# A change to a kernel

A Trainium2 kernel in raw Bass. Each change is traced through the code before it is run; then its result is given, and at the end why.

## The inputs

From the reference program:

~~~python
D_MODEL = 1024
BATCH = 1
SEQ = 512
DEPTH = 2
DEC_BATCH = 1
DEC_SEQ = 64
PAST_LEN = 256
CHUNK = 64
Q_BLOCK = 128
H_A = 8
HD_A = 64
W_A = H_A * HD_A
H_B = 8
HD_B = 64
W_B = H_B * HD_B
H_IDX = 8
D_IDX = 64
MAX_SELECT = 256
N_BUCKETS = 32
MAX_DISTANCE = 128
LN_EPS = 1e-5
ALPHA = (2 * DEPTH) ** 0.25
BETA = (8 * DEPTH) ** -0.25
SB_SCALE = HD_A ** -0.5
ATT_SCALE = HD_B ** -0.5
SPLIT_SIZES = (W_A, W_A, W_A, W_A, W_B, HD_B, HD_B, W_B, H_IDX * D_IDX, D_IDX, H_IDX, D_MODEL, D_MODEL)
D_IN = 4 * W_A + 2 * W_B + 2 * HD_B + H_IDX * D_IDX + D_IDX + H_IDX + 2 * D_MODEL
kernel_name = 'stickbreak_dsa_hybrid_stream_step'
_drawn_inputs = setup_inputs
def setup_inputs(seed: int = 0) -> dict:
    key = jax.random.key(seed)
    ks = jax.random.split(key, 18)
    nrm = jax.random.normal
    f32 = jnp.float32
    col_scale = jnp.concatenate([jnp.full((n,), s, f32) for n, s in zip(
        SPLIT_SIZES, (1.0, 1.0, BETA, 1.0, 1.0, 1.0, BETA, 1.0, 1.0, 1.0, 1.0, 1.0, 1.0))])
    return {
        'x_prompt': nrm(ks[0], (BATCH, SEQ, D_MODEL), f32),
        'x_sample': nrm(ks[1], (DEC_BATCH, DEC_SEQ, D_MODEL), f32),
        'cache_sb_k': nrm(ks[2], (DEPTH, DEC_BATCH, PAST_LEN, H_A, HD_A), f32),
        'cache_sb_v': BETA * nrm(ks[3], (DEPTH, DEC_BATCH, PAST_LEN, H_A, HD_A), f32),
        'cache_dsa_k': nrm(ks[4], (DEPTH, DEC_BATCH, PAST_LEN, HD_B), f32),
        'cache_dsa_v': BETA * nrm(ks[5], (DEPTH, DEC_BATCH, PAST_LEN, HD_B), f32),
        'cache_idx_k': nrm(ks[6], (DEPTH, DEC_BATCH, PAST_LEN, D_IDX), f32),
        'ln_in_g': 1.0 + 0.02 * nrm(ks[7], (D_MODEL,), f32),
        'ln_in_b': 0.02 * nrm(ks[8], (D_MODEL,), f32),
        'w_in': nrm(ks[9], (DEPTH, D_MODEL, D_IN), f32) * (D_MODEL ** -0.5) * col_scale,
        'b_in': 0.02 * nrm(ks[10], (DEPTH, D_IN), f32),
        'w_proj_a': nrm(ks[11], (DEPTH, W_A, D_MODEL), f32) * (W_A ** -0.5),
        'w_proj_b': nrm(ks[12], (DEPTH, W_B, D_MODEL), f32) * (W_B ** -0.5),
        'w_out': nrm(ks[13], (DEPTH, D_MODEL, D_MODEL), f32) * (D_MODEL ** -0.5) * BETA,
        'ln_g': 1.0 + 0.02 * nrm(ks[14], (DEPTH, D_MODEL), f32),
        'ln_b': 0.02 * nrm(ks[15], (DEPTH, D_MODEL), f32),
        'rel_bias': 0.2 * nrm(ks[16], (N_BUCKETS, H_B), f32),
    }
def setup_inputs(seed=0):
    import zlib
    import numpy as np
    out = dict(_drawn_inputs(seed))
    spreads = {}
    factors = {'cache_sb_k': 8.0,
     'cache_sb_v': 8.0,
     'cache_dsa_k': 5.506,
     'cache_dsa_v': 4.447,
     'cache_idx_k': 4.958,
     'ln_in_g': 2.79,
     'ln_in_b': 2.923,
     'w_proj_b': 3.886,
     'rel_bias': 8.0}
    for name, (base, spread) in spreads.items():
        noise = np.random.default_rng([zlib.crc32(name.encode()), seed]).standard_normal(out[name].shape)
        drawn = base * np.exp(spread * noise) if base else spread * noise
        out[name] = __import__('jax').numpy.asarray(drawn.astype(out[name].dtype))
    for name, factor in factors.items():
        out[name] = (out[name] * factor).astype(out[name].dtype)
    return out
~~~

## The kernel

This version passes the check below. Parts that the changes do not touch are left out, as marked.

~~~python
import numpy as np
import concourse.bass as bass
from concourse import mybir
from contextlib import ExitStack
D = 1024
DEPTH = 2
SEQ = 512
DEC = 64
PAST = 256
TOK = DEC + SEQ
KEYS = PAST + TOK
NH = 8
# ... lines 13 to 16 left out
ALPHA = (2 * DEPTH) ** 0.25
# ... lines 18 to 22 left out
HALF = TOK // 2
# ... lines 24 to 40 left out
UNITS = ([("KI", 0)] + [("QI", m) for m in range(4)] + [("KV", 0)]
# ... lines 42 to 45 left out
U = {x: n for n, x in enumerate(UNITS)}
N_WO = U[("WO", 0)]
N_G = U[("GB", 0)]
# ... lines 49 to 54 left out
assert NC % 2 == 0 and NU % 2 == 0
FIRST_UNIT = [sum(c[2] for c in CHUNKS[:n]) for n in range(NC + 1)]
DMAS = [2 if c[0] == "PR" else 1 for c in CHUNKS]
SLOT_DMAS = [sum(DMAS[n] for n in range(s, NC, 2)) for s in range(2)]
# ... lines 59 to 65 stand in the diff
NG = GROUP[-1] + 2
assert NG % 2 == 0
SUMS = ("A21+A22", "S1-A11", "A12-S2", "A11-A21")
# ... lines 69 to 75 stand in the diff
QUARTERS += [("WO", q, i) for q in range(4) for i in range(2)]
# ... lines 77 to 95 stand in the diff
def groups_through(u):
    return GROUP[u] + (2 if UNITS[u][0] == "PR" else 1)
def act_evacs(u):
    return sum(1 for k, _ in UNITS[:u] if k not in ("PR", "GA", "GB"))
N_EV = act_evacs(N_WO)
BIAS_COL = {"QA": 0, "KA": 4, "VA": 8, "GA": 12, "QB": 16, "KV": 20, "GB": 21, "QI": 25, "KI": 29, "RA": 30, "RB": 38}
NBIAS = 46
TILES = [(128 * i, 128) for i in range(4)] + [(SEQ, DEC)]
# ... lines 104 to 118 left out
    at = sum(128 * (j + 1) for j in range(i))
# ... lines 120 to 129 left out
A_UNITS = 8
Y_ORDER = [4, 5, 6, 7, 0, 1, 2, 3]
# ... lines 132 to 139 left out
def build(nc, A, outs):
# ... lines 141 to 147 left out
    with ctx:
        def sb(name, shape, dt):
            return ctx.enter_context(nc.sbuf_tensor(name, shape, dt))
        def sem(name):
            return ctx.enter_context(nc.semaphore(name))
# ... lines 153 to 158 left out
        xT_hi = sb("xT_hi", [128, K8, TOK], f32r)
# ... lines 160 to 163 left out
        qy = sb("qy", [128, 8, TOK], f32)
# ... lines 165 to 169 left out
        before = sb("before", [128, 640], bf16)
# ... lines 171 to 197 left out
        with ExitStack() as layout:
            layout.enter_context(nc.sbuf_tensor("below_keys", [128, PAIRS * SEQ + PAIRS * 2 * DEC + PAIRS * KEYS + 7 * W], f32))
            kb_hi, kb_lo, ki_hi, ki_lo = (layout.enter_context(nc.sbuf_tensor(n, [128, KEYS], f32r))
                                          for n in ("kb_hi", "kb_lo", "ki_hi", "ki_lo"))
        with ExitStack() as layout:
            wo_hi = layout.enter_context(nc.sbuf_tensor("wo_hi", [128, 4, 1024], f32r))
# ... lines 204 to 211 stand in the diff
            n = int(np.prod(shape))
            assert at + n <= REGION, (at, n)
            v = attn[:, at:at + n]
            if len(shape) == 2:
# ... lines 216 to 253 left out
        ps = ctx.enter_context(nc.psum_tensor("ps", [128, 8, 512], f32))
# ... lines 255 to 287 left out
        s_grp = sem("dense_group_done")
        s_ev = sem("dense_evacuated")
# ... lines 290 to 338 left out
        s_ylo_v = sem("last_y_low_parts_by_vector")
        s_ylo = sem("y_lo_ready")
        s_mul = sem("merge_step")
        s_mhi = sem("merged_hi_ready")
        s_mlo = sem("merged_lo_ready")
        s_qhi_w = sem("weight_quarter_hi_ready")
        s_qlo_w = sem("weight_quarter_lo_ready")
        s_qdone = sem("weight_quarter_used")
        s_whi = sem("second_w_out_hi_ready")
        s_wlo = sem("second_w_out_lo_ready")
        s_wsum = sem("weight_sums_ready")
        s_tf = sem("token_sum_steps")
        s_th = sem("token_sum_hi_ready")
        s_st = sem("block_products_combined")
# ... lines 353 to 358 stand in the diff
        s_spare = sem("sqrt_table_loaded")
        s_rstd = sem("rstd_ready")
        s_scaled = sem("x_times_g")
# ... lines 362 to 387 left out
        def unit_views(u):
            kind, _ = UNITS[u]
            c = CHUNK_OF[u]
            at = u - FIRST_UNIT[c]
            k8 = raw[c % 2][:, :].rearrange("p (k c) -> p k c", k=8)
# ... lines 393 to 399 stand in the diff
                src = k8[:, :, 128 * at:128 * at + cols]
                dst = [x[u % 2][:, :].rearrange("p (k c) -> p k c", k=8)[:, :, 0:cols] for x in (w_hi, w_lo)]
            return src, dst[0], dst[1]
        t3 = stage[:, :, :].rearrange("p a n -> p (a n)")[:, 0:4 * HALF].rearrange("p (k n) -> p k n", k=4)
        t24 = x_nat[:, :, :].rearrange("p a n -> p (a n)")[:, 12 * HALF:16 * HALF].rearrange("p (k n) -> p k n", k=4)
# ... lines 405 to 410 left out
        def quarter_views(Q):
            kind, n, i = QUARTERS[Q]
            cols = slice(512 * (Q % 2), 512 * (Q % 2) + 512)
            hi, lo = (x[Q % 4 // 2][:, cols] for x in (w_hi, w_lo))
# ... lines 415 to 417 left out
            hi, lo = (x.rearrange("p (k c) -> p k c", k=4) for x in (hi, lo))
# ... lines 419 to 424 left out
        def sig_slot(kind, m):
            return (4 if (m // 2) % 2 else 0) + (2 if kind == "RB" else 0) + m % 2
        def y_row(i):
            return 4 + i if i < 4 else i - 4
        def y_head(act, L, i):
            if i == Y_ORDER[0]:
                act.wait_ge(s_va_st, L * 32 + 32)
            act.wait_ge(s_gate, L * 8 + Y_ORDER.index(i) + 1)
# ... lines 433 to 503 left out
        def _(pe):
            mm = nc.tensor.matmul
# ... lines 506 to 531 left out
            def x_transpose(L, t):
                t0, n = TILES[t]
                for kk in range(2):
# ... lines 535 to 538 left out
                    elif L:
                        pe.wait_ge(s_res, (L - 1) * 10 + i + 1)
# ... lines 541 to 545 left out
            for L in range(DEPTH):
                def wait_evacuated(g):
                    if g >= 2:
                        u = max(n for n in range(T0) if GROUP[n] <= g - 2)
                        if UNITS[u][0] == "PR":
                            pe.wait_ge(s_mul, L * 16 + 2 * UNITS[u][1] + g - 2 - GROUP[u] + 1)
                        else:
                            pe.wait_ge(s_ev, L * N_EV + act_evacs(u) + (UNITS[u][0] not in ("GA", "GB")))
                def product(g, stationary, moving, rows_out, bank=None):
                    n = len(stationary)
                    for half in range(2):
                        out = ps[0:rows_out, (2 * (g % 2) if bank is None else bank) + half, 0:HALF]
                        for k in range(n):
                            (ah, al), (bh, bl) = stationary[k], moving[k]
                            for i, (a, b) in enumerate(((ah, bh), (ah, bl), (al, bh))):
                                last = mm(out, a, b[:, HALF * half:HALF * (half + 1)],
                                          start=(k == 0 and i == 0), stop=(k == n - 1 and i == 2))
                    last.then_inc(s_grp, 1)
                def dense(u):
                    kind, m = UNITS[u]
                    pe.wait_ge(s_lo, L * T0 + u + 2)
                    _, hi, lo = unit_views(u)
                    st = [(hi[:, k, :], lo[:, k, :]) for k in range(8)]
                    if kind == "PR":
# ... lines 570 to 581 stand in the diff
                            for i, (a, b) in enumerate(((hi, xT_hi), (hi, xT_lo), (lo, xT_hi))):
                                last = mm(out, a[:, k, :], b[:, k, QI_AT:TOK], start=(k == 0 and i == 0),
                                          stop=(k == 7 and i == 2))
                        last.then_inc(s_grp, 1)
                        return
                    mv = [(xT_hi[:, k, :], xT_lo[:, k, :]) for k in range(8)]
                    product(GROUP[u], st, mv, HD + NH if kind == "KI" else 128)
                def front(u, half):
                    if half == 0:
                        pe.wait_ge(s_lo, L * T0 + u + 2)
# ... lines 592 to 594 left out
                    if L:
                        pe.wait_ge(s_res, L * 10 - (2 if u == 0 else 0))
                    _, hi, lo = unit_views(u)
# ... lines 598 to 605 left out
                    if half:
                        last.then_inc(s_grp, 1)
# ... lines 608 to 622 left out
                pe.wait_ge(s_ev, L * N_EV + 1)
# ... lines 624 to 658 left out
                def dense_with_scores(u, s):
# ... lines 660 to 662 left out
                    _, hi, lo = unit_views(u)
# ... lines 664 to 744 left out
                def qa_group(n, ks):
# ... lines 746 to 755 left out
                    _, hi, lo = unit_views(u)
# ... lines 757 to 781 left out
                def stick_transpose(p):
# ... lines 783 to 789 left out
                    for hh in range(2):
                        for i, at, nk in A_TILES[c]:
                            for b in range(i + 1):
                                src = (256 if c == 2 else 512) * hh + at + 128 * b
                                bank, dst = (2, src) if c == 2 else (2 + hh, at + 128 * b)
# ... lines 795 to 825 left out
                def dense_half(n):
                    u = N_G + n // 2
                    if n % 2 == 0:
                        pe.wait_ge(s_lo, L * T0 + u + 2)
# ... lines 830 to 833 left out
                    _, hi, lo = unit_views(u)
# ... lines 835 to 839 left out
                    last.then_inc(s_grp if n % 2 else s_gd, 1)
                pe.wait_ge(s_ev, L * N_EV + act_evacs(N_QA))
# ... lines 842 to 869 left out
                stick_values(NP - 1)
                for u in range(N_G + A_UNITS, T0):
                    dense(u)
# ... lines 873 to 879 stand in the diff
                        pe.wait_ge(s_mul, L * 16 + 2 * n + i // 2 + 1)
                    elif i == 0:
                        pe.wait_ge(s_c11, L * N_PAIR + pair_of(kind, n) + 1)
                    else:
                        pe.wait_ge(s_st, L * 7 * N_PAIR + 7 * pair_of(kind, n) + (0, 2, 6, 4, 5, 7)[i])
                first, second = slice(0, 4), slice(4, 8)
# ... lines 886 to 890 left out
                def quarter_product(Q, out, moving, go_on=False):
                    pe.wait_ge(s_qlo_w, L * NQ + Q + 1)
                    _, hi, lo = quarter_views(Q)
                    bh, bl = moving
                    for k in range(4):
                        for i, (a, b) in enumerate(((hi, bh), (hi, bl), (lo, bh))):
                            last = mm(out, a[:, k, :], b[:, k, :], start=(k == 0 and i == 0 and not go_on),
                                      stop=(k == 3 and i == 2), skip_group_check=True)
                    return last
                def pair_products(kind, J):
                    for i in range(7):
                        if i == 2:
# ... lines 903 to 911 stand in the diff
                def merge_products(m):
                    for i in range(2):
                        for half in range(2):
                            cols = slice(HALF * half, HALF * half + HALF)
                            bank_free("PR", m, 2 * i + half)
# ... lines 917 to 923 stand in the diff
                    merge_products(2 * J + 1)
                def out_products(u, t, bank, first, last_k):
# ... lines 926 to 938 stand in the diff
                    pe.wait_ge(s_mlo, L * 8 + 2 * q + 2)
                    for t in range(5):
                        if q == 0 and t % 2 == 0:
                            pe.wait_ge(s_mul, L * 16 + 13 + t // 2)
                        last = out_products(N_WO + q, t, (4, 5, 6, 7, 0)[t], q == 0, q == 3)
                        if q == 3:
                            last.then_inc(s_wo, 1)
                for t in range(5):
                    if t < 2:
                        pe.wait_ge(s_mul, L * 16 + 16)
                    elif t >= 3:
                        pe.wait_ge(s_res, L * 10 + 3 + t)
# ... lines 951 to 958 left out
        def _(act):
            act_f = nc.scalar.activation
            def head_of(L, u):
# ... lines 962 to 967 left out
                elif u < T0:
                    act.wait_ge(s_grp, L * NG + groups_through(u - 2))
                else:
                    act.wait_ge(s_qdone, L * N_USED + Q_WO)
                src, hi, _ = unit_views(u)
                act_f(hi, src, ACT.Copy).then_inc(s_hi if u < T0 else s_whi, 1)
# ... lines 974 to 1048 left out
            for L in range(DEPTH):
                def head(u):
                    head_of(L, u)
                def evacuate(u):
# ... lines 1053 to 1057 left out
                    bank = 2 * (g % 2)
# ... lines 1059 to 1157 left out
                def token_major(j):
# ... lines 1159 to 1161 left out
                    if kind == "KV":
                        dst = kv_nat[:, 0:5, :]
                    elif kind == "KA":
                        dst = stage[:, m % 2, :].rearrange("p (t n) -> p t n", t=5)
# ... lines 1166 to 1169 left out
                    else:
                        if m == 0:
                            act.wait_ge(s_acc, L * NH * N_IDX + NH * N_IDX)
                        dst = v_a[:, 0:5, 128 * m:128 * m + 128]
# ... lines 1174 to 1267 left out
                def quarter_head(Q):
                    kind, n, i = QUARTERS[Q]
                    c = CHUNK_OF[U[(kind, 2 * n if kind in ("RA", "RB") else n)]]
                    if i == 0 and (kind in ("RA", "RB") or n % 2 == 0):
                        act.wait_ge(s_arr[c % 2], L * 16 * SLOT_DMAS[c % 2] + 16 * arrived_at(c))
                    if kind in ("RA", "RB") and ST_LEFT[i][0] == "S":
                        made = (1, 2, 4, 3)[int(ST_LEFT[i][1]) - 1]
                        act.wait_ge(s_wsum, L * 4 * N_PAIR + 4 * pair_of(kind, n) + made)
                    if Q < 4:
                        act.wait_ge(s_grp, L * NG + groups_through(T0 - 2 + Q // 2))
                    else:
                        act.wait_ge(s_qdone, L * N_USED + Q - 3)
                    src, hi, _ = quarter_views(Q)
                    act_f(hi, src, ACT.Copy).then_inc(s_qhi_w, 1)
                def token_sum_hi(dst, src, made):
                    act.wait_ge(s_tf, L * 14 + made)
                    act_f(dst, src, ACT.Copy).then_inc(s_th, 1)
                def merged_hi(m):
                    act.wait_ge(s_pr, L * 8 + m + 1)
                    act_f(late_m_hi[:, m, :], qy[:, sig_slot("RA", m), :], ACT.Copy).then_inc(s_mhi, 1)
                def pair_sigmoids(kind, J, next_quarters):
                    P = pair_of(kind, J)
                    q0 = L * N_USED + QAT[(kind, J, 0)]
                    slot = [qy[:, sig_slot(kind, 2 * J + n), :] for n in range(2)]
# ... lines 1292 to 1302 stand in the diff
                        quarter_head(next_quarters[i])
                        if i == 4:
                            act.wait_ge(s_st, L * 7 * N_PAIR + 7 * P + 4)
                            act_f(slot[0][:, HALF:TOK], slot[0][:, HALF:TOK], ACT.Sigmoid,
                                  bias=bias[:, col[0]:col[0] + 1]).then_inc(s_ev, 1)
                    act.wait_ge(s_st, L * 7 * N_PAIR + 7 * P + 7)
                    act_f(slot[1], slot[1], ACT.Sigmoid, bias=bias[:, col[1]:col[1] + 1]).then_inc(s_ev, 1)
                for n, u in enumerate(range(N_G + A_UNITS, N_G + A_UNITS + 3)):
                    evacuate(u)
# ... lines 1312 to 1331 stand in the diff
                    for m in (2 * J, 2 * J + 1):
                        q = QAT[("PR", m, 0)]
                        quarter_head(q + 4)
                        quarter_head(q + 5)
                        merged_hi(m)
# ... lines 1337 to 1344 left out
        def _(dve):
# ... lines 1346 to 1350 left out
            v.memset(x_nat[DEC:128, 4, :], 0.0).then_inc(s_const_b, 1)
            def layer_norm(L, t):
# ... lines 1353 to 1357 left out
                v.scalar_tensor_tensor(row, row, mean_var[:, t, 0:1], gb[:, 0, :], ALU.subtract,
                                       ALU.mult).then_inc(s_scaled, 1)
# ... lines 1360 to 1363 left out
                for half, signal in ((slice(0, 512), s_x0), (slice(512, D), s_x)):
                    v.scalar_tensor_tensor(x_nat[:, t, half], x_nat[:, t, half], rstd[:, t:t + 1], gb[:, 1, half],
                                           ALU.mult, ALU.add).then_inc(signal, 1)
            def x_rest(L, t):
                t0, n = TILES[t]
                for kk in range(2):
# ... lines 1370 to 1372 left out
                    v.tensor_tensor(xT_lo[:, 4 * kk:4 * kk + 4, t0:t0 + n],
                                    ps[:, 4 + i % 4, 0:4 * n].rearrange("p (k n) -> p k n", k=4), hi,
                                    ALU.subtract).then_inc(s_xlo, 1)
# ... lines 1376 to 1388 left out
            def first_x_rest(i):
                dve.wait_ge(s_xhi, i + 1)
                src, hi = first_views(i)
                if i < 8:
                    pair, b = divmod(i, 4)
                    lo = xT_lo[:, 2 * b:2 * b + 2, 256 * pair:256 * pair + 256]
                else:
                    lo = xT_lo[:, 4 * (i - 8):4 * (i - 8) + 4, SEQ:TOK]
# ... lines 1397 to 1407 left out
            def first_rest(u):
                dve.wait_ge(s_hi, u + 1)
                src, hi, lo = unit_views(u)
# ... lines 1411 to 1435 left out
            for L in range(DEPTH):
# ... lines 1437 to 1562 left out
                def mask_z(p):
# ... lines 1564 to 1572 left out
                    def both(a):
# ... lines 1574 to 1595 left out
                def gate_half(n):
# ... lines 1597 to 1599 left out
                    if n % 2:
                        dve.wait_ge(s_grp, L * NG + groups_through(N_G + n // 2))
# ... lines 1602 to 1606 left out
                    v.tensor_scalar(gate[:, i, HALF * (n % 2):HALF * (n % 2) + HALF], ps[:, 4 + n % 2, 0:HALF],
                                    bias[:, col:col + 1], None, ALU.add).then_inc(s_gh, 1)
                def ya_out(m):
                    dve.wait_ge(s_av, L * NP + A_CHUNKS * m + A_CHUNKS)
                    v.tensor_copy(qy[:, 4 + m, SEQ:TOK], ps[:, 7, 0:DEC]).then_inc(s_ya, 1)
                    v.tensor_copy(qy[:, 4 + m, 0:SEQ], ps[:, 6, :]).then_inc(s_ya, 1)
                b11, b12 = ([x[:, 0:4, HALF * n:HALF * n + HALF].bitcast(f32) for x in (xT_hi, xT_lo)] for n in range(2))
                b21, b22 = ([x[:, 4:8, HALF * n:HALF * n + HALF].bitcast(f32) for x in (xT_hi, xT_lo)] for n in range(2))
                def token_sum_step(n, out, in0, in1, op):
                    dve.wait_ge(s_tf, L * 14 + n)
                    v.tensor_tensor(out, in0, in1, op).then_inc(s_tf, 1)
                def token_sum_early(n):
                    if n == 0:
                        dve.wait_ge(s_ki_st, L * 32 + 32)
                        dve.wait_ge(s_kv_st, L * 64 + 64)
                        token_sum_step(0, t1[:, :, :], b12[0], b11[0], ALU.subtract)
                    elif n == 1:
                        token_sum_step(1, t1[:, :, :], t1[:, :, :], b12[1], ALU.add)
                    elif n == 2:
                        token_sum_step(2, t1[:, :, :], t1[:, :, :], b11[1], ALU.subtract)
                    elif n == 3:
                        for slot in range(2):
                            dve.wait_ge(s_ka_st[slot], L * 64 + 64)
                        token_sum_step(3, t3, b22[0], b12[0], ALU.subtract)
                    elif n == 4:
                        token_sum_step(4, t3, t3, b22[1], ALU.add)
                    elif n == 5:
                        token_sum_step(5, t3, t3, b12[1], ALU.subtract)
                def token_sums_late():
                    token_sum_step(6, t24, b22[0], t1[:, :, :], ALU.subtract)
                    token_sum_step(7, t24, t24, b22[1], ALU.add)
                    dve.wait_ge(s_th, L * 4 + 1)
                    token_sum_step(8, t1_lo[:, :, :], t1[:, :, :], t1_hi[:, :, :].bitcast(f32), ALU.subtract)
                    dve.wait_ge(s_th, L * 4 + 2)
                    token_sum_step(9, t3_lo[:, :, :], t3, t3_hi[:, :, :].bitcast(f32), ALU.subtract)
# ... lines 1642 to 1647 stand in the diff
                def weight_sums(kind, J, steps):
                    P = pair_of(kind, J)
                    c = CHUNK_OF[U[(kind, 2 * J)]]
                    a11, a12, a21, a22 = (weight_block(J, kind, n) for n in ("A11", "A12", "A21", "A22"))
                    s1, s2, s3, s4 = (weight_sum(n) for n in range(4))
                    done = L * 4 * N_PAIR + 4 * P
                    if 0 in steps:
                        dve.wait_ge(s_arr[c % 2], L * 16 * SLOT_DMAS[c % 2] + 16 * arrived_at(c))
                        if P:
                            dve.wait_ge(s_qlo_w, L * NQ + quarter_of_pair(P - 1) + 4)
                        v.tensor_tensor(s1, a21, a22, ALU.add).then_inc(s_wsum, 1)
                        dve.wait_ge(s_wsum, done + 1)
                        v.tensor_tensor(s2, s1, a11, ALU.subtract).then_inc(s_wsum, 1)
                    if 1 in steps:
                        if P:
                            dve.wait_ge(s_qlo_w, L * NQ + quarter_of_pair(P - 1) + 6)
                        dve.wait_ge(s_wsum, done + 2)
                        v.tensor_tensor(s4, a12, s2, ALU.subtract).then_inc(s_wsum, 1)
                        v.tensor_tensor(s3, a11, a21, ALU.subtract).then_inc(s_wsum, 1)
                def combine(kind, J, steps):
                    P = pair_of(kind, J)
                    at = L * 7 * N_PAIR + 7 * P
                    q0 = L * N_USED + QAT[(kind, J, 0)]
                    one, two = (qy[:, sig_slot(kind, 2 * J + n), :] for n in range(2))
                    acc, c22, c12 = two[:, 0:HALF], two[:, HALF:TOK], one[:, HALF:TOK]
# ... lines 1673 to 1683 stand in the diff
                        dve.wait_ge(s_st, at + 1)
                        v.tensor_tensor(acc, acc, bank(1), ALU.add).then_inc(s_st, 1)
                    if 1 in steps:
                        dve.wait_ge(s_qdone, q0 + 4)
                        dve.wait_ge(s_st, at + 2)
                        v.tensor_tensor(c12, acc, bank(3), ALU.add).then_inc(s_st, 1)
                        dve.wait_ge(s_qdone, q0 + 5)
                        dve.wait_ge(s_st, at + 3)
                        v.tensor_tensor(c12, c12, bank(4), ALU.add).then_inc(s_st, 1)
                    if 2 in steps:
                        dve.wait_ge(s_qdone, q0 + 6)
                        v.tensor_tensor(acc, acc, bank(5), ALU.add).then_inc(s_st, 1)
                        dve.wait_ge(s_st, at + 5)
                        v.tensor_tensor(c22, acc, bank(3), ALU.add).then_inc(s_st, 1)
                        dve.wait_ge(s_qdone, q0 + 7)
                        v.tensor_tensor(acc, acc, bank(6), ALU.add).then_inc(s_st, 1)
# ... lines 1700 to 1724 left out
                gate_half(0)
                sum_later(1)
                for p in range(A_LAG, NP + A_LAG + 1):
                    if p < NP:
# ... lines 1729 to 1736 stand in the diff
                        sum_later(p - 1)
                dve.wait_ge(s_ya, L * 2 * PAIRS + 2 * PAIRS)
                for n, i in enumerate(Y_ORDER):
# ... lines 1740 to 1753 stand in the diff
                    for t in range(5):
                        row = x_nat[:, t, :]
                        v.tensor_tensor(row, row, gain_in, ALU.mult).then_inc(s_x_in, 1)
                    for t in range(5):
                        row = x_nat[:, t, :]
                        dve.wait_ge(s_x_in, t + 1)
                        v.tensor_tensor(row, row, shift_in, ALU.add).then_inc(s_x_in, 1)
                    dve.wait_ge(s_x_in, 10)
                def merge(m):
# ... lines 1763 to 1771 stand in the diff
                        sg = qy[:, sig_slot(kind, m), :].rearrange("p (a n) -> p a n", a=2)
                        v.tensor_tensor(sg, sg, ps[:, bank:bank + 2, 0:HALF], ALU.mult).then_inc(s_mul, 1)
# ... lines 1774 to 1785 stand in the diff
                    weight_sums("RB", J, (1,))
                    combine("RA", J, (2,))
                    combine("RB", J, (0, 1, 2))
                    merge(2 * J)
# ... lines 1790 to 1794 left out
                dve.wait_ge(s_back, L * 16 + 16)
                def residual(j, t):
                    nt = TILES[t][1]
                    n = 5 * j + t
# ... lines 1799 to 1805 stand in the diff
                    residual(0, t)
                dve.wait_ge(s_gb, L * 32 + 32)
                for t in range(6):
# ... lines 1809 to 1814 left out
        def _(pool):
            g = nc.gpsimd
            pool.sem_inc(s_lo, 1)
            for L in range(DEPTH):
                def rest(u):
                    pool.wait_ge(s_hi, L * T0 + u + 1)
                    src, hi, lo = unit_views(u)
                    half = lo.shape[1] // 2
                    g.tensor_tensor(lo[:, 0:half, :], src[:, 0:half, :], hi[:, 0:half, :].bitcast(f32), ALU.subtract)
                    g.tensor_tensor(lo[:, half:, :], src[:, half:, :], hi[:, half:, :].bitcast(f32),
                                    ALU.subtract).then_inc(s_lo, 1)
                if L:
                    rest(0)
                pool.wait_ge(s_lo, L * T0 + 2)
# ... lines 1829 to 1842 left out
                def softmax_query_lo(u):
                    m = UNITS[u][1]
                    pool.wait_ge(s_qhi, L * 8 + 4 + m + 1)
                    g.tensor_tensor(q_lo[:, m, :], qy[:, 4 + m, :], q_hi[:, m, :].bitcast(f32), ALU.subtract).then_inc(s_qblo, 1)
# ... lines 1847 to 1870 left out
                def masked_bias(s):
# ... lines 1872 to 1886 left out
                    g.tensor_tensor(mb[:, far:nk], mask[0:n, mk + far:mk + nk], bn, ALU.add).then_inc(s_mb, 1)
# ... lines 1888 to 1903 left out
                def log_weight(p):
# ... lines 1905 to 1907 left out
                    g.tensor_tensor(z, z, sp_slot[p % 3][:, 0:w], ALU.subtract).then_inc(s_lw, 1)
                rest(N_QA + 5)
                for p in range(NP):
                    log_weight(p)
                    for n in HALVES_AT.get(p + 1, []):
                        if n % 2:
                            rest(N_G + 2 + n // 2)
                for n in range(6, A_UNITS):
                    rest(N_G + 2 + n)
                def y_rest(i):
# ... lines 1918 to 1943 stand in the diff
                    for m in (2 * J, 2 * J + 1):
                        q = QAT[("PR", m, 0)]
                        if L == 0 and m == 6:
                            pool.wait_ge(s_qdone, q)
# ... lines 1948 to 1952 left out
                pool.wait_ge(s_mlo, L * 8 + 8)
# ... lines 1954 to 1957 left out
                for u in range(N_WO + 4, NU):
                    pool.wait_ge(s_whi, L * 4 + u - N_WO - 3)
                    src, hi, lo = unit_views(u)
                    g.tensor_tensor(lo[:, 0, :], src[:, 0, :], hi[:, 0, :].bitcast(f32), ALU.subtract)
                    g.tensor_tensor(lo[:, 1, :], src[:, 1, :], hi[:, 1, :].bitcast(f32), ALU.subtract).then_inc(s_wlo, 1)
# ... lines 1963 to 2002 left out
~~~

## The check

Each version is built for the chip and then run in the instruction-level simulator with its race detector on. The run must end, and the outputs must be finite and agree with the reference within bounds. A version can fail by a data race, a semaphore race, a deadlock, NaN or inf, wrong values, a read of memory that it has not written, or a refusal by the build. The simulator fills memory that was never written with NaN and refuses most reads of bytes that still belong to an earlier tile.

## Change 1, to the kernel above

~~~diff
--- before.py
+++ after.py
@@ -59,7 +59,8 @@
 CHUNK_OF = [n for n, c in enumerate(CHUNKS) for _ in range(c[2])]
 def arrived_at(c):
     return sum(DMAS[n] for n in range(c % 2, c + 1, 2))
-T0 = U[("RA", 2)]
+J0 = 2
+T0 = U[("RA", 2 * J0)]
 GROUP = []
 for _k, _m in UNITS[:T0]:
     GROUP.append(GROUP[-1] + (2 if UNITS[len(GROUP) - 1][0] == "PR" else 1) if GROUP else 0)
@@ -69,7 +70,7 @@
 ST_LEFT = ("A11", "S2", "A12", "S1", "S4", "S3", "A22")
 ST_BANK = (0, 1, 0, 2, 3, 4, 5)
 QUARTERS = []
-for _J in range(1, 4):
+for _J in range(J0, 4):
     QUARTERS += [(k, _J, i) for k in ("RA", "RB") for i in range(7)]
     QUARTERS += [("PR", m, i) for m in (2 * _J, 2 * _J + 1) for i in range(2)]
 Q_WO = len(QUARTERS)
@@ -77,19 +78,19 @@
 NQ = len(QUARTERS)
 N_USED = NQ - 2
 QAT = {x: n for n, x in enumerate(QUARTERS)}
-N_PAIR = 6
-TOKEN_SUM_AT = {13: (0,), 14: (1, 2), 15: (3,)}
+N_PAIR = 2 * (4 - J0)
+PR_BANK = (0, 4, 4, 0)
 def pair_of(kind, J):
-    return 2 * (J - 1) + (kind == "RB")
+    return 2 * (J - J0) + (kind == "RB")
 def quarter_of_pair(P):
-    return QAT[(("RA", "RB")[P % 2], P // 2 + 1, 0)]
+    return QAT[(("RA", "RB")[P % 2], P // 2 + J0, 0)]
 BANK_USES = []
-for _J in range(1, 4):
+for _J in range(J0, 4):
     BANK_USES += [(k, _J, i) for k in ("RA", "RB") for i in range(6)]
     BANK_USES += [("PR", m, 2 * i + h) for m in (2 * _J, 2 * _J + 1) for i in range(2) for h in range(2)]
 BANK_AT = {x: n for n, x in enumerate(BANK_USES)}
 def tail_bank(kind, n, i):
-    return BANK_AT[(kind, n, i)] % 8
+    return (BANK_AT[(kind, n, i)] + 4) % 8
 def quarters_through(c):
     kind, n, _ = CHUNKS[c]
     return QAT[(kind, n, 6)] + 1 if kind in ("RA", "RB") else QAT[(kind, 2 * n + 1, 1)] + 1
@@ -204,8 +205,10 @@
             wo_lo = layout.enter_context(nc.sbuf_tensor("wo_lo", [128, 4, 1024], f32r))
         late_y_hi = sb("late_y_hi", [128, 8, TOK], f32r)
         late_y_lo = sb("late_y_lo", [128, 8, TOK], f32r)
-        late_m_hi = sb("late_m_hi", [128, 8, TOK], f32r)
-        late_m_lo = sb("late_m_lo", [128, 8, TOK], f32r)
+        late_m = sb("late_m", [128, 8, 2 * TOK], f32r)
+        late_m_hi = late_m[:, :, 0:TOK]
+        late_m_both = late_m[:, :, SEQ:TOK + DEC]
+        late_m_lo = late_m[:, :, TOK + DEC:2 * TOK]
         t2_hi = sb("t2_hi", [128, 4, HALF], f32r)
         sb("above_late", [128, REGION - 4 * 8 * TOK - 4 * HALF], f32)
         def view(at, *shape):
@@ -353,6 +356,7 @@
         s_c11 = sem("first_block_out_of_psum")
         s_wo = sem("w_out_tile_done")
         s_res = sem("residual_added")
+        s_res_hi = sem("sample_residual_high_parts_added")
         s_bnst = sem("bn_stats_ready")
         s_mv = sem("mean_var_ready")
         s_std = sem("std_ready")
@@ -393,7 +397,7 @@
             if kind == "WO":
                 src = raw[c % 2][:, :].rearrange("p (k c) -> p k c", k=4)[:, 2 * at:2 * at + 2, :]
                 j, q = divmod(u - N_WO, 4)
-                dst = [(y[:, q, :] if j else x[(q + 1) % 2][:, :]).rearrange("p (k c) -> p k c", k=2)
+                dst = [(y[:, q, :] if j else x[(q + Q_WO // 2) % 2][:, :]).rearrange("p (k c) -> p k c", k=2)
                        for x, y in ((w_hi, wo_hi), (w_lo, wo_lo))]
             else:
                 cols = HD + NH if kind == "KI" else 128
@@ -570,12 +574,19 @@
                         for i in range(2):
                             if m == 0:
                                 wait_evacuated(GROUP[u] + i)
+                            elif m == 2:
+                                pe.wait_ge(s_mul, L * 16 + 3 + i)
+                            elif m == 3:
+                                pe.wait_ge(s_ev, L * N_EV + act_evacs(U[("RB", 2 + i)]) + 1)
                             pe.wait_ge(s_ylo, L * 6 + 6)
                             pe.wait_ge(s_ylo_v, L * 2 + 2)
                             mv = [(late_y_hi[:, 4 * i + k, :], late_y_lo[:, 4 * i + k, :]) for k in range(4)]
-                            product(GROUP[u] + i, st[4 * i:4 * i + 4], mv, 128, 4 * m + 2 * i)
+                            product(GROUP[u] + i, st[4 * i:4 * i + 4], mv, 128, PR_BANK[m] + 2 * i)
                         return
-                    wait_evacuated(GROUP[u])
+                    if kind == "RA" and m >= 2:
+                        pe.wait_ge(s_mul, L * 16 + m - 1)
+                    else:
+                        wait_evacuated(GROUP[u])
                     if kind == "QI":
                         out = ps[:, 2 * (GROUP[u] % 2), 0:TOK - QI_AT]
                         for k in range(8):
@@ -873,7 +884,7 @@
                 def bank_free(kind, n, i):
                     at = BANK_AT[(kind, n, i)]
                     if at < 8:
-                        pe.wait_ge(s_mul, L * 16 + at // 2 + 1)
+                        pe.wait_ge(s_mul, L * 16 + 4 * J0 - 4 + at // 2 + 1)
                         return
                     kind, n, i = BANK_USES[at - 8]
                     if kind == "PR":
@@ -903,9 +914,9 @@
                             pe.wait_ge(s_st, L * 7 * N_PAIR + 7 * pair_of(kind, J) + 1)
                         else:
                             bank_free(kind, J, ST_BANK[i])
-                        if J == 1 and kind == "RA" and i == 1:
+                        if J == J0 and kind == "RA" and i == 1:
                             pe.wait_ge(s_tf, L * 14 + 11)
-                        if J == 1 and kind == "RA" and i == 6:
+                        if J == J0 and kind == "RA" and i == 6:
                             pe.wait_ge(s_tf, L * 14 + 14)
                         quarter_product(QAT[(kind, J, i)], ps[:, tail_bank(kind, J, ST_BANK[i]), 0:HALF], ST_RIGHT[i],
                                         i == 2).then_inc(s_qdone, 1)
@@ -917,7 +928,7 @@
                             last = quarter_product(QAT[("PR", m, i)], ps[:, tail_bank("PR", m, 2 * i + half), 0:HALF],
                                                    (late_y_hi[:, 4 * i:4 * i + 4, cols], late_y_lo[:, 4 * i:4 * i + 4, cols]))
                         last.then_inc(s_qdone, 1)
-                for J in range(1, 4):
+                for J in range(J0, 4):
                     pair_products("RA", J)
                     pair_products("RB", J)
                     merge_products(2 * J)
@@ -926,13 +937,21 @@
                     t0, nt = TILES[t]
                     _, hi, lo = unit_views(u)
                     q = (u - N_WO) % 4
+                    if t == 4:
+                        for k in range(2):
+                            both = late_m_both[:, 2 * q + k, :]
+                            for i, b in enumerate((hi, lo)):
+                                last = mm(ps[:, bank, :], both, b[:, k, :],
+                                          start=(first and k == 0 and i == 0), stop=(last_k and k == 1 and i == 1),
+                                          skip_group_check=True)
+                            if u < N_WO + 3:
+                                last.then_inc(s_qdone, 1)
+                        return last
                     for k in range(2):
                         for i, (a, b) in enumerate(((late_m_hi, hi), (late_m_hi, lo), (late_m_lo, hi))):
                             last = mm(ps[0:nt, bank, :], a[:, 2 * q + k, t0:t0 + nt], b[:, k, :],
                                       start=(first and k == 0 and i == 0), stop=(last_k and k == 1 and i == 2),
                                       skip_group_check=True)
-                        if t == 4 and u < N_WO + 3:
-                            last.then_inc(s_qdone, 1)
                     return last
                 for q in range(4):
                     pe.wait_ge(s_qlo_w, L * NQ + Q_WO + 2 * q + 2)
@@ -1292,11 +1311,7 @@
                     col = [BIAS_COL[kind] + 2 * J + n for n in range(2)]
                     for i in range(7):
                         if i == 2:
-                            if J == 1:
-                                act.wait_ge(s_ylo, L * 6 + 6)
-                                act.wait_ge(s_ylo_v, L * 2 + 2)
-                            else:
-                                act.wait_ge(s_mlo, L * 8 + 2 * J - 2)
+                            act.wait_ge(s_mlo, L * 8 + 2 * J - 2)
                             act.wait_ge(s_qdone, q0 + 3)
                             act_f(slot[0][:, 0:HALF], ps[:, tail_bank(kind, J, 0), 0:HALF], ACT.Sigmoid,
                                   bias=bias[:, col[0]:col[0] + 1]).then_inc(s_c11, 1)
@@ -1312,20 +1327,27 @@
                     head(u + 2)
                     y_head(act, L, Y_ORDER[2 * n + 2])
                     y_head(act, L, Y_ORDER[2 * n + 3])
-                    if n == 1:
+                for u in range(N_G + A_UNITS + 3, T0):
+                    kind, m = UNITS[u]
+                    if kind != "PR":
+                        evacuate(u)
+                    if u + 2 < T0:
+                        head(u + 2)
+                    else:
+                        quarter_head(2 * (m % 2))
+                        quarter_head(2 * (m % 2) + 1)
+                    if kind == "PR":
+                        merged_hi(m)
+                    if (kind, m) == ("RA", 2):
                         act.wait_ge(s_gate, L * 8 + 8)
                         token_sum_hi(t1_hi[:, :, :], t1[:, :, :], 3)
+                    if (kind, m) == ("RA", 3):
                         token_sum_hi(t3_hi[:, :, :], t3, 6)
+                    if (kind, m) == ("RB", 2):
                         token_sum_hi(t2_hi[:, :, :], t24, 8)
-                evacuate(T0 - 3)
-                head(T0 - 1)
-                act.wait_ge(s_grp, L * NG + groups_through(T0 - 3))
-                token_sum_hi(xT_hi[:, 0:4, HALF:TOK], t24, 13)
-                for m in range(2):
-                    quarter_head(2 * m)
-                    quarter_head(2 * m + 1)
-                    merged_hi(m)
-                for J in range(1, 4):
+                    if (kind, m) == ("RB", 3):
+                        token_sum_hi(xT_hi[:, 0:4, HALF:TOK], t24, 13)
+                for J in range(J0, 4):
                     q = QAT[("RA", J, 0)]
                     pair_sigmoids("RA", J, range(q + 4, q + 11))
                     pair_sigmoids("RB", J, range(q + 11, q + 18))
@@ -1642,6 +1664,7 @@
                     dve.wait_ge(s_th, L * 4 + 3)
                     token_sum_step(10, t2_lo[:, :, :], t24, t2_hi[:, :, :].bitcast(f32), ALU.subtract)
                     token_sum_step(11, t24, b21[0], t24, ALU.subtract)
+                    token_sum_step(12, t24, t24, b21[1], ALU.add)
                 def last_token_sum_lo():
                     dve.wait_ge(s_th, L * 4 + 4)
                     token_sum_step(13, t4_lo[:, :, :], t24, b12[0], ALU.subtract)
@@ -1673,11 +1696,7 @@
                     def bank(i):
                         return ps[:, tail_bank(kind, J, ST_BANK[i]), 0:HALF]
                     if 0 in steps:
-                        if J == 1:
-                            dve.wait_ge(s_ylo, L * 6 + 6)
-                            dve.wait_ge(s_ylo_v, L * 2 + 2)
-                        else:
-                            dve.wait_ge(s_mlo, L * 8 + 2 * J - 2)
+                        dve.wait_ge(s_mlo, L * 8 + 2 * J - 2)
                         dve.wait_ge(s_qdone, q0 + 1)
                         v.tensor_copy(acc, bank(0)).then_inc(s_st, 1)
                         dve.wait_ge(s_qdone, q0 + 2)
@@ -1729,8 +1748,6 @@
                         mask_z(p)
                     for n in HALVES_AT[p - 1]:
                         gate_half(n)
-                        for step in TOKEN_SUM_AT.get(n, ()):
-                            token_sum_early(step)
                     if p > A_LAG and (p - A_LAG) % A_CHUNKS == 0:
                         ya_out((p - A_LAG) // A_CHUNKS - 1)
                     if p <= NP:
@@ -1740,14 +1757,12 @@
                     dve.wait_ge(s_silu, L * A_UNITS + n + 1)
                     y = qy[:, y_row(i), :]
                     v.tensor_tensor(y, y, gate[:, i, :], ALU.mult).then_inc(s_gate, 1)
-                token_sum_early(4)
-                token_sum_early(5)
-                token_sums_late()
+                for n in range(3):
+                    token_sum_early(n)
                 for n, i in enumerate(Y_ORDER[6:]):
                     dve.wait_ge(s_yhi, L * 8 + 7 + n)
                     v.tensor_tensor(late_y_lo[:, i, :], qy[:, y_row(i), :], late_y_hi[:, i, :].bitcast(f32),
                                     ALU.subtract).then_inc(s_ylo_v, 1)
-                token_sum_step(12, t24, t24, b21[1], ALU.add)
                 def scale_and_shift_x():
                     dve.wait_ge(s_back, 16)
                     dve.wait_ge(s_gb_in, 32)
@@ -1763,9 +1778,9 @@
                     u = U[("PR", m)]
                     dve.wait_ge(s_ev, L * N_EV + act_evacs(u))
                     for i, kind in enumerate(("RA", "RB")):
-                        if m < 2:
+                        if u < T0:
                             dve.wait_ge(s_grp, L * NG + GROUP[u] + i + 1)
-                            bank = 4 * m + 2 * i
+                            bank = PR_BANK[m] + 2 * i
                         else:
                             dve.wait_ge(s_qdone, L * N_USED + QAT[("PR", m, i)] + 1)
                             bank = tail_bank("PR", m, 2 * i)
@@ -1774,12 +1789,18 @@
                     dve.wait_ge(s_mul, L * 16 + 2 * m + 2)
                     a, b = qy[:, sig_slot("RA", m), :], qy[:, sig_slot("RB", m), :]
                     v.tensor_tensor(a, a, b, ALU.add).then_inc(s_pr, 1)
-                weight_sums("RA", 1, (0,))
+                token_sum_early(3)
                 merge(0)
-                weight_sums("RA", 1, (1,))
+                token_sum_early(4)
+                merge(1)
+                token_sum_early(5)
+                token_sums_late()
+                weight_sums("RA", J0, (0,))
+                merge(2)
+                weight_sums("RA", J0, (1,))
                 last_token_sum_lo()
-                merge(1)
-                for J in range(1, 4):
+                merge(3)
+                for J in range(J0, 4):
                     combine("RA", J, (0,))
                     weight_sums("RB", J, (0,))
                     combine("RA", J, (1,))
@@ -1799,7 +1820,13 @@
                     dve.wait_ge(s_wo, L * 10 + n + 1)
                     xs = x_nat[0:nt, t, 512 * j:512 * j + 512]
                     bank = ((4, 5, 6, 7, 0), (1, 2, 3, 1, 2))[j][t]
-                    v.scalar_tensor_tensor(xs, xs, ALPHA, ps[0:nt, bank, :], ALU.mult, ALU.add).then_inc(s_res, 1)
+                    if t < 4:
+                        v.scalar_tensor_tensor(xs, xs, ALPHA, ps[:, bank, :], ALU.mult, ALU.add).then_inc(s_res, 1)
+                    else:
+                        v.scalar_tensor_tensor(xs, xs, ALPHA, ps[0:nt, bank, :], ALU.mult,
+                                               ALU.add).then_inc(s_res_hi, 1)
+                        dve.wait_ge(s_res_hi, L * 2 + j + 1)
+                        v.tensor_tensor(xs, xs, ps[nt:2 * nt, bank, :], ALU.add).then_inc(s_res, 1)
                     dve.wait_ge(s_res, L * 10 + n + 1)
                     v.bn_stats(stats[:, t, 6 * j:6 * j + 6], x_nat[:, t, 512 * j:512 * j + 512]).then_inc(s_bnst, 1)
                 for t in range(5):
@@ -1918,26 +1945,31 @@
                     pool.wait_ge(s_yhi, L * 8 + Y_ORDER.index(i) + 1)
                     g.tensor_tensor(late_y_lo[:, i, :], qy[:, y_row(i), :], late_y_hi[:, i, :].bitcast(f32),
                                     ALU.subtract).then_inc(s_ylo, 1)
-                for n in range(4):
-                    if n < 3:
-                        y_rest(Y_ORDER[2 * n])
-                        y_rest(Y_ORDER[2 * n + 1])
-                    if n < 3:
-                        rest(N_G + A_UNITS + 2 + n)
+                for n in range(3):
+                    y_rest(Y_ORDER[2 * n])
+                    y_rest(Y_ORDER[2 * n + 1])
+                    rest(N_G + A_UNITS + 2 + n)
                 def quarter_rest(Q):
                     pool.wait_ge(s_qhi_w, L * NQ + Q + 1)
                     src, hi, lo = quarter_views(Q)
                     g.tensor_tensor(lo, src, hi.bitcast(f32), ALU.subtract).then_inc(s_qlo_w, 1)
                 def merged_rest(m):
                     pool.wait_ge(s_mhi, L * 8 + m + 1)
-                    g.tensor_tensor(late_m_lo[:, m, :], qy[:, sig_slot("RA", m), :],
-                                    late_m_hi[:, m, :].bitcast(f32), ALU.subtract).then_inc(s_mlo, 1)
-                rest(T0 - 1)
-                for m in range(2):
-                    quarter_rest(2 * m)
-                    quarter_rest(2 * m + 1)
-                    merged_rest(m)
-                for J in range(1, 4):
+                    merged = qy[:, sig_slot("RA", m), :]
+                    g.tensor_tensor(late_m_lo[:, m, :], merged[:, 0:SEQ],
+                                    late_m_hi[:, m, 0:SEQ].bitcast(f32), ALU.subtract)
+                    g.tensor_tensor(late_m_both[:, m, DEC:2 * DEC], merged[:, SEQ:TOK],
+                                    late_m_hi[:, m, SEQ:TOK].bitcast(f32), ALU.subtract).then_inc(s_mlo, 1)
+                for u in range(N_G + A_UNITS + 3, T0):
+                    kind, m = UNITS[u]
+                    if u + 2 < T0:
+                        rest(u + 2)
+                    else:
+                        quarter_rest(2 * (m % 2))
+                        quarter_rest(2 * (m % 2) + 1)
+                    if kind == "PR":
+                        merged_rest(m)
+                for J in range(J0, 4):
                     q = QAT[("RA", J, 0)]
                     for Q in range(q + 4, q + 18):
                         quarter_rest(Q)
~~~

### Trace

1. Hunks in order.
   - `J0 = 2`; T0 becomes `U[("RA", 4)]`. QUARTERS, N_PAIR (4), pair_of, quarter_of_pair and BANK_USES start at J0. tail_bank is shifted by 4, and PR_BANK is new.
   - late_m_hi and late_m_lo become slices of one buffer, with late_m_both between them. Semaphore s_res_hi is new.
   - The WO weight slot uses `(q + Q_WO // 2) % 2`.
   - PE: new waits for dense PR 2 and 3 and for RA 2 and 3; bank_free offset; token-sum waits at J0; out_products for t == 4 uses late_m_both.
   - ACT: s_ylo/s_ylo_v waits removed; unit loop to T0 with the token-sum high parts spread through it.
   - DVE: token sums and merges reordered, step 12 moved, residual in two adds for t == 4.
   - Pool: merged_rest in two writes, new unit loop.

2. Unit order. The old ACT code evacuates N_G+8 to N_G+10, then T0-3, then heads T0-1. That fits RA0, RA1, RB0, RB1, PR0, PR1 before the old T0. The new T0 adds six units, RA2 to PR3, assuming the unseen rows of UNITS repeat the pattern. T0 keeps its parity. NG grows by 4 + 4 = 8 and stays even.

3. Quarter counts. Each J gives 7 + 7 + 4 = 18, so Q_WO = 36, NQ = 44 and N_USED = 42. s_qdone gets 36 plus 2 for each of three WO units, which is 42. The new t == 4 branch keeps its increment inside `for k in range(2)`, so the 2 holds. WO quarter 36+2q+i has slot `Q%4//2` = q%2, and unit_views gives (q+18)%2 = q%2. With the old 54 it was (q+27)%2, which is q+1. Both agree.

4. Dense PSUM banks. Let g be the group of RA0; the old NG was g+8 and even, so g is even. RA0/RB0 use banks 0-1, RA1/RB1 use 2-3, PR0 uses 0-3 and PR1 uses 4-7.
   - RA2 (g+8) uses banks 0-1, last held by PR0 i=0. Its wait is `s_mul, L * 16 + m - 1` = 1, which is merge(0) i=0.
   - RA3 uses 2-3 and waits for 2, the second multiply.
   - RB2 falls to wait_evacuated(g+10), which picks RA2 by group g+8 and waits for its s_ev. RB3 does so for RA3.
   - PR2 uses 4-7 after PR1, waiting for s_mul 3 and 4. PR3 uses 0-3 and waits for the evacuations of RB2 and RB3.
   Every reuse has its reader ahead of it.

5. Tail banks. RA J=2 has indices 0..5, banks 4,5,6,7,0,1. bank_free for at 0 waits for s_mul 16L + 4 + 0 + 1 = 5, merge(2) i=0, banks 4-5. at 2 gives 6 (banks 6-7), at 4 gives 7 (0-1, PR3 i=0), at 6 gives 8 (2-3). For J=3, PR6 has indices 32..35, so (32+4)%8 = 4..7, and PR7 lies on 0..3. out_products waits 13 at bank 4 (PR6 i=0), 14 at bank 6 and 15 at bank 0, as those banks require. PR4 starts at index 12, bank 0, so `bank:bank + 2` never wraps.

6. Does losing `act.wait_ge(s_ylo, L * 6 + 6)` expose qy? sig_slot for m=2,3 gives rows 4..7, holding y_row(0..3), which Pool and DVE still read for late_y_lo. These rows are now written by the dense evacuations of RA2 to RB3. Their products come on PE after dense PR0, which waits for `s_ylo, L * 6 + 6` and `s_ylo_v, L * 2 + 2`. Evacuating a product has to follow its s_grp, so the order holds transitively; the wait inside evacuate is left out. For J=2 in the tail, rows 0..3 wait on s_mlo 2, after both readers of merged 0 and 1.

7. Does t4 overwrite xT too early? ACT writes `xT_hi[:, 0:4, HALF:TOK]` after evacuate(RB3). RB3 is the last dense unit using xT, since PR uses late_y. The removed explicit s_grp wait named the old RB1, so its role passes to that evacuation. DVE's last reads of that area as x are in steps 0 and 5, before the s_tf 13 that ACT awaits. t4_lo waits for s_th 4, so it also follows.

8. Deadlock trace over ACT, DVE and Pool.
   - ACT: RB1, head PR1; head RA2, merged_hi(0); head RA3, merged_hi(1); RA2, head RB2, t1_hi at s_tf 3; RA3, head RB3, t3_hi at 6; RB2, head PR2, t2_hi at 8; RB3, head PR3, t4 at 13; quarters 0-1, merged_hi(2); quarters 2-3, merged_hi(3).
   - DVE: steps 0..3, merge 0, 4, merge 1, 5, 6, 7, then s_th 1. ACT reaches t1_hi after merges 0 and 1, which are already past. s_th 2 and 3 need RA3 and RB2, which need only s_mul 2 and earlier evacuations.
   - Steps 10..12 give s_tf 13 before ACT needs it. Then weight_sums step 0 waits for the RA chunk of J=2. Quarter 1 is S2 and needs s_wsum 2, supplied by that step; quarter 3 is S1, needing 1.
   - last_token_sum_lo waits for s_th 4, reached by ACT before merged_hi(2). merge(3) follows. No cycle appears.
   - Pool rests each unit in the order of the heads, then quarters 0-3 with merged 2 and 3.
   The loader's waits for reusing raw are left out.

9. late_m arithmetic. Width is 2·576 = 1152. late_m_hi is 0:576, late_m_both 512:640, late_m_lo 640:1152 (512 wide). Pool writes 640:1152 and `late_m_both[:, m, DEC:2 * DEC]`, columns 576:640; ACT writes 0:576. Every column is written, and total size is unchanged. For t < 4, t0+nt ≤ 512 fits late_m_lo. The first Pool write has no increment. Each Q7 core takes up an instruction after its share of the previous one, and s_mlo rises when all cores have finished the second, so the first has landed too.

10. Sample product. `both` is 128 columns, so output rows 0..63 are high·w and 64..127 are low·w, against hi and lo weights. Their sum is the three old products plus low·low, a smaller error. Output is 128 × 512 fp32, one bank. start covers all rows at k=0, i=0 of the first q; stop falls at k=1, i=1.

11. Residual. The first add signals s_res_hi, and the second waits `L * 2 + j + 1` before rereading xs, closing the Vector read-after-write that the Trainium skill's VectorE page warns of. s_res rises once per tile, ten per layer, only after both reads of the bank. For j=1, t=4 uses bank 2 and waits for s_res 7, the reader of tile 1 in bank 2.

12. Is `ps[nt:2 * nt, bank, :]` legal beside xs at partition 0? It is a single PSUM input with one SBUF input. The same VectorE page restricts differing start partitions only between two SBUF inputs. Starts 0 and 64 lie on quadrants.

13. Quarter_head(0) waits for PR2's group, slot 0 with T0 even; Q=2 waits for PR3. The PE waits for s_tf 11 and 14 at J0 cover t2_lo and t4_lo, and t1/t3 parts end by 10.

14. No fault was found. The riskiest new access is evacuating RA2 into qy row 4, closed by PR0's s_ylo and s_ylo_v waits earlier in PE order; next is the partition-64 read, closed by step 12. The remaining risk sits in left-out loader lines and evacuate. The forecast is a pass.

Verdict before the run: it passes the check (chance of passing: 85 in 100).

### Result

The version passed the check. It also gave the right result on a Trainium2 chip.

## Why change 1 passed

A near version failed with a data race:

~~~text
RaceCondition: Single-core race (core 0)
READ(w_hi1) without proper synchronization with prior op WRITE(w_hi1) which is Activation instruction #410, but this READ is only synchronized with Activation instructions through #408.
Prior Instruction I-9006 : ACT Activation wait:S[weight_quarter_used]>=35 out=[dt.float32r@w_hi1_set:[[1024, 128], [1, 512]]] in=[dt.float32@raw0_set+1024:[[2048, 128], [1, 512]], 0, 1, 0] func=ActivationFunctionType.Copy  update:S[weight_quarter_hi_ready]++1
[cut]
~~~

From that version to this one:

~~~diff
--- before.py
+++ after.py
@@ -398,5 +398,5 @@
                 src = raw[c % 2][:, :].rearrange("p (k c) -> p k c", k=4)[:, 2 * at:2 * at + 2, :]
                 j, q = divmod(u - N_WO, 4)
-                dst = [(y[:, q, :] if j else x[(q + 1) % 2][:, :]).rearrange("p (k c) -> p k c", k=2)
+                dst = [(y[:, q, :] if j else x[(q + Q_WO // 2) % 2][:, :]).rearrange("p (k c) -> p k c", k=2)
                        for x, y in ((w_hi, wo_hi), (w_lo, wo_lo))]
             else:
@@ -945,4 +945,6 @@
                                           start=(first and k == 0 and i == 0), stop=(last_k and k == 1 and i == 1),
                                           skip_group_check=True)
+                            if u < N_WO + 3:
+                                last.then_inc(s_qdone, 1)
                         return last
                     for k in range(2):
@@ -951,6 +953,4 @@
                                       start=(first and k == 0 and i == 0), stop=(last_k and k == 1 and i == 2),
                                       skip_group_check=True)
-                        if t == 4 and u < N_WO + 3:
-                            last.then_inc(s_qdone, 1)
                     return last
                 for q in range(4):
~~~

The easiest break was the weight-slot parity. Starting the pairs at `J0 = 2` cuts `Q_WO` from 54 to 36, which moves output quarter `36 + 2q` to slot `Q % 4 // 2` = `q % 2`. The expression `x[(q + Q_WO // 2) % 2]` gives the same slot.

The near version kept `(q + 1) % 2`, so output unit 0 read `w_hi1`. Its PE wait, `Q_WO + 2 * q + 2` = 38, covers quarters 0 to 37. The ACT instruction in the message waits for `S[weight_quarter_used]>=35` and writes the first 512 columns of `w_hi1`. By `Q - 3` that is quarter 38, belonging to unit 1. The read therefore had no order with it, and the message says so: synchronized through #408 while the write is #410. The reading matmul is not printed; unit 0 is the likely one. Unit 0 would also have had the wrong weights (not run).

A second fault waited there. In the near version the tile-4 branch returned before its `s_qdone` increment, so the count stopped at 36, while `quarter_head(40)` would wait for 37: a stall (not run). The present version increments inside that branch.

The deciding rule is the code's own slot arithmetic, and the message confirms it.

The trace in hindsight. Step 3 decided it: slots agree at `q % 2`, and `s_qdone` reaches 36 + 6 = 42. Those are the two places where the near version differed.

Step 7 is false in "DVE's last reads of that area as x are in steps 0 and 5". In the code `b12[0]` is `xT_hi[:, 0:4, HALF:TOK]`, read as x in token steps 0 and 3; step 5 reads `b12[1]`, in `xT_lo`. Both come before `s_tf` 13, so the conclusion stands.

Step 2 rested on the unseen rows of `UNITS`, step 6 on the left-out wait in `evacuate`, and step 8 on the left-out loader waits. The simulator pass shows no race or stall there in that run; the chip run gave the right values.

To carry over. When a change alters how many weight quarters precede a block, recompute the parity of the buffer slot on both the writing and the reading side, and recount the semaphore increments on every early-return path.
